# A change to a kernel

A Trainium2 kernel in Tile. Each change is traced through the code before it is run; then its result is given, and at the end why.

## The inputs

From the reference program:

~~~python
D_MODEL = 1024
BATCH = 1
SEQ = 2048
DEPTH = 1
N_MIXERS = 4
EPS = 1e-6
CONV_WIDTH = 31
HGRN_EXPAND = 128
HGRN_HEADS = D_MODEL // HGRN_EXPAND
HGRN_CHUNK = 64
POOL_WINDOWS = (2, 4, 8, 16)
POOL_GROUPS = len(POOL_WINDOWS)
POOL_DIM = D_MODEL // POOL_GROUPS
SB_HEADS = 16
SB_HEAD_DIM = D_MODEL // SB_HEADS
SB_BLOCK = 128
MOE_GROUPS = 4
MOE_EXPERTS_PER_GROUP = 8
MOE_EXPERTS = MOE_GROUPS * MOE_EXPERTS_PER_GROUP
MOE_TOP_K = 2
MOE_HIDDEN = D_MODEL // 2
MOE_BLOCK = 128
kernel_name = "hybrid_interleaved_conv_hgrn2_pool_stickbreak_hmoe"
_drawn_inputs = setup_inputs
def setup_inputs(seed: int = 0) -> dict:
    key = jax.random.key(seed)
    ks = iter(jax.random.split(key, 40))
    def nrm(shape, scale):
        return jax.random.normal(next(ks), shape, jnp.float32) * scale
    D = D_MODEL
    NA, NB, NC, ND = (_n_layers_of(m) for m in range(N_MIXERS))
    inv = D ** -0.5
    E, F = MOE_EXPERTS, MOE_HIDDEN
    return {
        "x": nrm((BATCH, SEQ, D), 1.0),
        "c": nrm((BATCH, D), 1.0),
        "ada_w": nrm((DEPTH, D, 6 * D), 0.5 * inv),
        "ada_b": nrm((DEPTH, 6 * D), 0.02),
        "norm_mix_g": 1.0 + nrm((DEPTH, D), 0.05),
        "norm_ffn_g": 1.0 + nrm((DEPTH, D), 0.05),
        "final_g": 1.0 + nrm((D,), 0.05),
        "conv_w_in": nrm((NA, D, 2 * D), inv),
        "conv_b_in": nrm((NA, 2 * D), 0.02),
        "conv_w_dw": nrm((NA, CONV_WIDTH, D), CONV_WIDTH ** -0.5),
        "conv_b_dw": nrm((NA, D), 0.02),
        "conv_ln_g": 1.0 + nrm((NA, D), 0.05),
        "conv_ln_b": nrm((NA, D), 0.02),
        "conv_w_out": nrm((NA, D, D), inv),
        "hgrn_w_in": nrm((NB, D, 4 * D), inv),
        "hgrn_lb_logits": nrm((DEPTH, D), 0.5),
        "hgrn_norm_g": 1.0 + nrm((NB, D), 0.05),
        "hgrn_w_out": nrm((NB, D, D), inv),
        "pool_w": nrm((NC, POOL_GROUPS, POOL_DIM, POOL_DIM), POOL_DIM ** -0.5),
        "pool_b": nrm((NC, D), 0.02),
        "pool_scale": 1.0 + nrm((NC, D), 0.1),
        "sb_w_qkv": nrm((ND, D, 3 * D), inv),
        "sb_w_out": nrm((ND, D, D), inv),
        "moe_w_rg": nrm((DEPTH, D, MOE_GROUPS), inv),
        "moe_b_rg": nrm((DEPTH, MOE_GROUPS), 0.01),
        "moe_w_re": nrm((DEPTH, D, E), inv),
        "moe_b_re": nrm((DEPTH, E), 0.01),
        "moe_w_gate": nrm((DEPTH, E, D, F), inv),
        "moe_w_up": nrm((DEPTH, E, D, F), inv),
        "moe_w_down": nrm((DEPTH, E, F, D), F ** -0.5),
    }
def setup_inputs(seed=0):
    import zlib
    import numpy as np
    out = dict(_drawn_inputs(seed))
    spreads = {}
    factors = {'ada_b': 2.886,
     'norm_mix_g': 4.592,
     'norm_ffn_g': 3.051,
     'conv_b_in': 8.0,
     'conv_b_dw': 7.935,
     'conv_ln_g': 4.365,
     'conv_ln_b': 8.0,
     'moe_b_rg': 8.0,
     'moe_b_re': 8.0}
    for name, (base, spread) in spreads.items():
        noise = np.random.default_rng([zlib.crc32(name.encode()), seed]).standard_normal(out[name].shape)
        drawn = base * np.exp(spread * noise) if base else spread * noise
        out[name] = __import__('jax').numpy.asarray(drawn.astype(out[name].dtype))
    for name, factor in factors.items():
        out[name] = (out[name] * factor).astype(out[name].dtype)
    return out
~~~

## The kernel

This version passes the check below. Parts that the changes do not touch are left out, as marked.

~~~python
import math
from contextlib import ExitStack
import concourse.bass as bass
import concourse.tile as tile
from concourse import mybir
from concourse._compat import with_exitstack
from concourse.bass import ds
F32 = mybir.dt.float32
F16 = mybir.dt.float16
F32R = mybir.dt.float32r
BF16 = mybir.dt.bfloat16
I32 = mybir.dt.int32
U32 = mybir.dt.uint32
AF = mybir.ActivationFunctionType
OP = mybir.AluOpType
AX = mybir.AxisListType
PSUM = bass.MemoryType.PSUM
DRAM = bass.MemoryType.DRAM
P = 128
T = 2048
D = 1024
KD = D // P
F = 512
KF = F // P
E = 32
OUT_ROWS = T + P
G = 4
EG = 8
NT = T // P
CH = 512
N = [512, 512, 512, 512]
NCH = len(N)
NS = NCH * KD
PIECES = [(c, 0, n) for c, n in enumerate(N)]
PIECES[-1:] = [(len(N) - 1, h * N[-1] // 2, N[-1] // 2) for h in range(2)]
T0 = [sum(N[:c]) for c in range(NCH)]
TPC = [n // P for n in N]
W = 31
HALO = W - 1
EPS = 1e-6
PROFILE = ([(3, 32), (3, 0), (2, 64), (2, 32), (2, 0), (1, 64), (1, 64)] + [(1, 32)] * 6 + [(1, 0)] * 9
           + [(0, 64)] * 8 + [(0, 32)] * 2)
EARLY = 2
EREST = PROFILE[0][1]
NEARLY = EARLY * 128 + EREST
NRB = T // P
NOV = T * 2 // P + E
def order():
    small = [p for p in range(E) if not PROFILE[p][0]]
    large = [p for p in range(E) if PROFILE[p][0] and p != LATE]
    steps, ahead = [], AHEAD
    def add(p, b):
        nonlocal ahead
        steps.append((p, b))
        rows = 128 if b >= 0 else PROFILE[p][1]
        ahead += {128: 17.0, 64: 11.5, 32: 6.5}[rows] - 3.0
    while large or small:
        p = None
        if large and (ahead <= 0 or not small or 0 in large):
            p = large.pop(0 if ahead <= LARGE or 0 in large or len(large) < 2 else -1)
        elif small:
            add(small[0], -1)
            ahead -= 17.5
            small.pop(0)
            continue
        n, r = PROFILE[p]
        for b in ([-1] if r else []) + [*range(n)]:
            if b > 0 and (p or b >= EARLY):
                while small and ahead > 0:
                    add(small.pop(0), -1)
                    ahead -= 17.5
            add(p, b)
        ahead -= 17.5
        if not p:
            ahead = AHEAD
    return steps + [(LATE, b) for b in range(PROFILE[LATE][0])]
LATE = 1
assert PROFILE[LATE][1] == 0
AHEAD, LARGE = 0.0, -5.0
ORDER = order()
RAWB, HLB = 5, 12
FIRSTL = 1
LASTU = 600
MOE_URGENT = 600
TAPS = [[(0, 18)] * 3 + [(2, 13)] * 5, [(2, 14)] * KD, [(1, 16)] * KD, [(2, 14)] * 5 + [(4, 7)] * 3]
MAXQ = max(q for t in TAPS for q, _ in t)
RW = CH + 4 * (MAXQ - 1)
WPB, WRB, UPB = 8, 1, 4
TMPB = {"nT": 1, "yo": 1, "acc2": 2, "prod": 3}
BANKS = {"po": 1, "pa": 1, "pg": 1, "tr": 2, "lg": 1, "acc": 1, "out": 1}
LAG_DW, LAG_LN, LAG_OUT = 1, 2, 3
DELAY = 2
AFT = (3, 4)
FIRST_AFTER = 2
URGENT = 1500
COLS = {}
_n = 0
for _name, _w in (("adab", 48), ("gm", KD), ("gf", KD), ("b_in", 16), ("b_dw", KD),
                  ("ln_g", KD), ("ln_b", KD), ("w_dw", KD * W), ("w_pe", KD * 4 * MAXQ), ("w_r", KD * 36), ("prof", 3)):
    COLS[_name] = (_n, _n + _w)
    _n += _w
NCOLS = _n
class Ring:
    def __init__(s, pool, name, n, *a):
        s.pools, s.next = [pool(f"{name}{i}", 1, *a) for i in range(n)], 0
    def tile(s, shape, dt, name):
        s.next += 1
        return s.pools[(s.next - 1) % len(s.pools)].tile(shape, dt, tag="t", name=name)
@with_exitstack
def moe_kernel(ctx, tc, x, cols, cvec, ada, fing, w_in, w_out, b_r, wgu, wd, out):
    nc = tc.nc
    V, S, Q = nc.vector, nc.scalar, nc.gpsimd
    const = ctx.enter_context(tc.tile_pool(name="const", bufs=1, reuse_waits="tile"))
    dram = ctx.enter_context(tc.tile_pool(name="dram", bufs=1, space=DRAM))
    x2acc = dram.tile([T + P, D], F32, name="x2acc")
    x1n_d = dram.tile([T, D], F32, name="x1n_d")
    wi_d = dram.tile([2, KD, 2, P, 4 * 256], F32, name="wi_d")
    wo_d = dram.tile([2, KD, P, D], F32, name="wo_d")
    g2_d = dram.tile([1, D], F32, name="g2_d")
    u_d = dram.tile([KD, P, HALO + T], F32, name="u_d")
    tab_d = dram.tile([E * P * NRB, 3], I32, name="tab_d")
    ov_d = dram.tile([NOV, 3], I32, name="ov_d")
    tabv = tab_d[:].rearrange("(e o b) c -> e o b c", o=P, b=NRB)
    p1 = ExitStack()
    def ct(shape, dt=F32, name=None):
        return const.tile(shape, dt, name=name)
    colt = ct([P, NCOLS], name="colt")
    with tc.high_priority(offset=3 * URGENT):
        nc.sync.dma_start(colt[:], cols)
    def col(name):
        a, b = COLS[name]
        return colt[:, a:b]
    ident = ct([P, P], name="ident")
    ones_f = ct([E, P], name="ones_f")
    prof = col("prof")[:E, :]
    upper = ct([P, P], BF16, name="upper")
    ones_bf = ct([P, P], BF16, name="ones_bf")
    iota_row = ct([P, P], name="iota_row")
    eps_t = ct([P, 1], name="eps_t")
    mhalf = ct([P, 8], name="mhalf")
    pcol = ct([P, 1], name="pcol")
    V.memset(eps_t[:], EPS)
    V.memset(mhalf[:], -0.5)
    V.memset(ones_bf[:], 1.0)
    Q.iota(iota_row[:], pattern=[[1, P]], base=0, channel_multiplier=0,
           allow_small_or_imprecise_dtypes=True)
    Q.iota(pcol[:], pattern=[[0, 1]], base=0, channel_multiplier=1,
           allow_small_or_imprecise_dtypes=True)
    V.tensor_scalar(ident[:], iota_row[:], pcol[:], None, op0=OP.is_equal)
    V.tensor_scalar(upper[:], iota_row[:], pcol[:], None, op0=OP.is_gt)
# ... lines 151 to 172 left out
    def pool(name, bufs=1, stack=None, **kw):
        return (stack or p1).enter_context(tc.tile_pool(name=name, bufs=bufs, reuse_waits="tile", **kw))
# ... lines 175 to 194 left out
    wr2 = c1.tile([P, KD, 64], F32, name="wr2")
    two = c1.tile([P, 36], F32, name="two")
    V.tensor_tensor(two[:], ident[:, :36], ident[:, 64:100], op=OP.add)
    halo = c0.tile([P, KD, HALO], F32, name="halo")
    V.memset(halo[:], 0.0)
    ent = c2.tile([P, NT, 2, 3], I32, name="ent")
    Q.iota(ent[:].rearrange("p i q c -> p i (q c)"), pattern=[[P, NT], [0, 6]], base=0, channel_multiplier=1)
    ini = c0.tile([P, NRB, 3], I32, name="ini")
    V.memset(ini[:].bitcast(F32), 0.0)
    Q.iota(ini[:, :, 1], pattern=[[0, NRB]], base=T, channel_multiplier=1)
    ebase = c2.tile([P, E], F32, name="ebase")
    V.tensor_scalar(ebase[:], iota_row[:, :E], float(P * NRB), None, op0=OP.mult)
    euler = c2.tile([P, 4 * (G + 1)], F32, name="euler")
    V.memset(euler[:], math.e)
    def urgent(offset=URGENT):
        return tc.high_priority(offset=offset)
    def group(name, slot):
        return grp[slot].tile([P, 4, D], F32, tag="grp", name=name)
    def bank(tag, name):
        return ps[tag].tile([P, 512], F32, tag=tag, name=name)
    def tmp(tag, name, shape=(P, 512), dt=F32):
        return sp[tag].tile(list(shape), dt, tag=tag, name=name)
    def raw(name, early):
        pool, tag = (zp, "zz") if early else (wr, name)
        return pool.tile([P, D], F32, tag=tag, name=name)
    def rsqrt(dst, src, n, scale, tag="ms"):
        m = sm.tile([P, 4], F32, tag=tag, name="ms")
        V.tensor_scalar(m[:, :n], src, scale, EPS, op0=OP.mult, op1=OP.add)
        Q.tensor_tensor(dst, m[:, :n], mhalf[:, :n], op=OP.pow)
    cb = wr.tile([P, D], F32, tag="cb", name="cb")
    with urgent(2 * URGENT):
        nc.sync.dma_start(cb[:], cvec.to_broadcast([P, D]))
        S.activation(cb[:], cb[:], AF.Silu)
    def mod_block(b, early):
        with urgent():
            r = raw("adar", True) if early else wp.tile([P, D], F32, tag="w", name="adar")
            nc.sync.dma_start(r[:], ada[b])
            V.scalar_tensor_tensor(r[:], r[:], 1.0, cb[:], op0=OP.mult, op1=OP.mult, accum_out=modc[:, b:b + 1])
            V.tensor_tensor(modc[:, b:b + 1], modc[:, b:b + 1], col("adab")[:, b:b + 1], op=OP.add)
    hT = {}
    def prep_load(c):
        xs = group("xs", c == 1)
        t0 = T0[c] // P
        if c == 1:
            with tc.issue_after(u_stores[2].ins):
                nc.sync.dma_start(xs[:, :TPC[c], :], x[T0[c]:T0[c] + N[c], :].rearrange("(i p) d -> p i d", p=P))
        elif c == 0:
            for i in range(TPC[c]):
                nc.sync.dma_start(xs[:, i, :], x[(t0 + i) * P:(t0 + i + 1) * P, :])
        else:
            nc.sync.dma_start(xs[:, :TPC[c], :], x[T0[c]:T0[c] + N[c], :].rearrange("(i p) d -> p i d", p=P))
        return xs
    def prep_norm(c, xs):
        with urgent():
            ss = sm.tile([P, 4], F32, tag="ss", name="ss")
            rs = sm.tile([P, 4], F32, tag="rs", name="rs")
            for i in range(TPC[c]):
                junk = tmp("nT", "junk", (P, D), BF16)
                S.activation(junk[:], xs[:, i, :], AF.Square, accum_out=ss[:, i:i + 1])
            rsqrt(rs[:, :TPC[c]], ss[:, :TPC[c]], TPC[c], 1.0 / D)
            for i in range(TPC[c]):
                S.activation(xs[:, i, :], xs[:, i, :], AF.Copy, scale=rs[:, i:i + 1])
    def parts(a):
        return a.rearrange("p (i q) -> p i q", q=P)
    def split(v, h, l):
        S.activation(h, v, AF.Copy)
        V.tensor_tensor(l, v, h.bitcast(F32), op=OP.subtract)
    def prep_tr(c, xs, k):
        with urgent():
            n = N[c]
            pb = bank("tr", "xT")
            for i in range(TPC[c]):
                nc.tensor.transpose(pb[:, i * P:(i + 1) * P], xs[:, i, k * P:(k + 1) * P], ident[:])
            h = hp[f"hh{k}"].tile([P, CH], F32R, name="hh", tag="h")
            l = hp[f"hl{k}"].tile([P, CH], F32R, name="hl", tag="h")
            v = xs[:, :TPC[c], k * P:(k + 1) * P]
            S.activation(v, parts(pb[:, :n]), AF.Identity, bias=modc[:, k:k + 1], scale=A1[:, k:k + 1])
            split(v, parts(h[:, :n]), parts(l[:, :n]))
            hT[k] = (h, l)
    def w_unit(c, src, dst, priority=1500):
        with urgent(priority):
            h = wp.tile([P, D], F32R, tag="w", name="wh")
            l = wp.tile([P, D], F32R, tag="w", name="wl")
            if c == 0:
                r = raw("wraw", src.tensor.name == w_in.tensor.name)
                nc.sync.dma_start(r[:], src)
                S.activation(h[:], r[:], AF.Copy)
                V.tensor_tensor(l[:], r[:], h[:].bitcast(F32), op=OP.subtract)
                nc.scalar.dma_start(dst[0], h[:].bitcast(F32))
                nc.scalar.dma_start(dst[1], l[:].bitcast(F32))
            else:
                nc.sync.dma_start(h[:].bitcast(F32), dst[0])
                nc.sync.dma_start(l[:].bitcast(F32), dst[1])
            return h, l
    def gemm(po, w, xx, n):
        for k in range(KD):
            xh, xl = xx[k]
            wh, wl = (w[m][:, k * P:(k + 1) * P] if len(w) == 2 else w[2 * m + k // 4][:, k % 4 * P:(k % 4 + 1) * P]
                      for m in range(2))
            nc.tensor.matmul(po[:, :n], wh, xh[:, :n], start=(k == 0), stop=False)
            nc.tensor.matmul(po[:, :n], wh, xl[:, :n], start=False, stop=False)
            nc.tensor.matmul(po[:, :n], wl, xh[:, :n], start=False, stop=(k == KD - 1))
    def w_last(j):
        if j < KD // 2:
            return w_unit(NCH - 1, None, (wo_d[0, j], wo_d[1, j]), 1)
        w = []
        for m, tag in enumerate(("hh", "hl")):
            for h in range(2):
                t = hp[f"{tag}{2 * j + h - KD}"].tile([P, CH], F32R, name="wlast", tag="h")
                nc.sync.dma_start(t[:].bitcast(F32), wo_d[m, j][:, h * 512:(h + 1) * 512])
                w.append(t)
        return w
    u_stores = {}
    def conv_in(c, j):
        n = N[c]
        u = up.tile([P, HALO + CH], F32, tag="u", name="u")
        uv = u[:, HALO:HALO + n]
        pg = bank("pg", "pg")
        gemm(pg, w_unit(c, w_in[j, 1], (wi_d[0, j, 1], wi_d[1, j, 1])), hT, n)
        with urgent():
            V.tensor_copy(u[:, :HALO], halo[:, j, :])
            S.activation(uv, pg[:, :n], AF.Tanh, bias=bh[:, 8 + j:9 + j], scale=0.5)
        pa = bank("pa", "pa")
        gemm(pa, w_unit(c, w_in[j, 0], (wi_d[0, j, 0], wi_d[1, j, 0])), hT, n)
        with urgent():
            S.activation(pa[:, :n], pa[:, :n], AF.Identity, bias=bh[:, j:j + 1], scale=0.5)
            V.scalar_tensor_tensor(uv, uv, 1.0, pa[:, :n], op0=OP.add, op1=OP.mult)
            u_stores[c * KD + j] = nc.sync.dma_start(u_d[j][:, HALO + T0[c]:HALO + T0[c] + n], u[:, HALO:HALO + n])
            if c + 1 < NCH:
                V.tensor_copy(halo[:, j, :], u[:, n:HALO + n])
        return u
    d32 = sm.tile([P, 32], F32, tag="d32", name="d32", bufs=1)
    V.tensor_copy(d32[:], ident[:, 0:32])
    for g in range(1, 4):
        V.tensor_tensor(d32[:], d32[:], ident[:, 32 * g:32 * g + 32], op=OP.add)
    shw = [P, 4 * MAXQ, 32]
    nc.scalar.dma_start(u_d[:, :, :HALO].rearrange("j p w -> p j w"), halo[:])
    rows = {}
    def pe_taps(c, j, acc):
        n = N[c]
        nq = TAPS[c][j][0]
        rw = n + 4 * (nq - 1)
        if c * KD + j == NS - 1:
            last = group("R", 0)[:].rearrange("p i d -> p (i d)")
            R = last[:, 4 * (D - RW):].rearrange("p (g w) -> p g w", g=4)
            Wd = last[:, 4 * (D - RW) - 128 * MAXQ:4 * (D - RW)].rearrange("p (q c) -> p q c", c=32)
        else:
            R = rp.tile([P, 4, RW], F32, tag="R", name="R")
            Wd = wdp.tile(shw, F32, tag="Wd", name="Wd")
        wj = col("w_pe")[:, j * 4 * MAXQ:(j + 1) * 4 * MAXQ]
        with urgent():
            Q.tensor_tensor(Wd[:, :, :], d32[:, None, :].to_broadcast(shw), wj[:, :, None].to_broadcast(shw), op=OP.mult)
            for s in range(4):
                rows[c * KD + j] = nc.sync.dma_start(R[32 * s:32 * s + 32, :, :rw],
                                  u_d[j][:, T0[c] + s:T0[c] + s + rw].rearrange("(g c) w -> c g w", g=4))
        for q in range(nq):
            for g in range(4):
                nc.tensor.matmul(acc[32 * g:32 * g + 32, :n], Wd[:, g * MAXQ + q, :],
                                 R[:, g, 4 * q:4 * q + n], start=(q == 0), stop=(q == nq - 1),
                                 tile_position=(0, 32 * g))
    def dw(c, j, u):
        n = N[c]
        wdw = col("w_dw")[:, j * W:(j + 1) * W]
        acc = None
        if TAPS[c][j][0]:
            acc = bank("pg" if c * KD + j == NS - 1 else "acc", "acc")
            pe_taps(c, j, acc)
        t0 = 4 * TAPS[c][j][0]
        t1 = t0 + TAPS[c][j][1]
        acc2 = tmp("acc2", "acc2")
        first = None
        for m, k in enumerate(range(t1, W)):
            pr = tmp("prod", "prod")
            S.activation(pr[:, :n], u[:, k:k + n], AF.Copy, scale=wdw[:, k:k + 1])
            if m == 0:
                first = pr
            elif m == 1:
                Q.tensor_tensor(acc2[:, :n], first[:, :n], pr[:, :n], op=OP.add)
            else:
                Q.tensor_tensor(acc2[:, :n], acc2[:, :n], pr[:, :n], op=OP.add)
        y = yp.tile([P, 512], F32, tag="y", name="y")
        with urgent(URGENT // 2):
            k = t0
            if acc is None:
                V.tensor_scalar(y[:, :n], u[:, k:k + n], wdw[:, k:k + 1], None, op0=OP.mult)
            else:
                V.scalar_tensor_tensor(y[:, :n], u[:, k:k + n], wdw[:, k:k + 1], acc[:, :n], op0=OP.mult, op1=OP.add)
        for k in range(t0 + 1, t1):
            V.scalar_tensor_tensor(y[:, :n], u[:, k:k + n], wdw[:, k:k + 1], y[:, :n], op0=OP.mult, op1=OP.add)
        V.scalar_tensor_tensor(y[:, :n], y[:, :n], col("b_dw")[:, j:j + 1], acc2[:, :n], op0=OP.add, op1=OP.add)
        return y
    def shared(c, kind, make):
        if (c, kind) not in kept:
            kept[c, kind] = make()
        return kept[c, kind]
    kept = {}
    def layer_norm(c, o, n, ys):
        with urgent():
            i0, ni = o // P, n // P
            mv = sm.tile([P, 4, 2], F32, tag="mv", name="mv")
            t = shared(c, "t", lambda: group("t", 0))
            for i in range(i0, i0 + ni):
                st = sm.tile([P, 2, 6], F32, tag="st", name="st")
# ... lines 398 to 406 left out
                rstd = sm.tile([P, 1], F32, tag="rstd", name="rstd")
                nmr = sm.tile([P, 1], F32, tag="nmr", name="nmr")
# ... lines 409 to 412 left out
            for k in range(KD):
# ... lines 414 to 416 left out
                zz = shared(c, f"z{k}", lambda: zp.tile([P, 2, CH], F32R, tag="zz", name="zz"))
# ... lines 418 to 422 left out
    def conv_out_load(c, o, n):
        if (c, o, n) == PIECES[-2]:
            xr = xq.tile([P, n // P, D], F32, name="xr")[:]
        else:
            xr = group("xr", 1)[:, :n // P, :]
        for i in range(n // P):
            nc.sync.dma_start(xr[:, i, :], x[T0[c] + o + i * P:T0[c] + o + (i + 1) * P, :])
        return xr, bank("lg" if o == 0 else "acc", "lg")
    def conv_out(c, o, n, j, z, xr, lg):
        end = c == NCH - 1
        w = wlast[j] if end else w_unit(c, w_out[j], (wo_d[0, j], wo_d[1, j]))
        po = bank("pa" if end and j % 2 else "po", "po")
        gemm(po, w, z, n)
        with urgent():
            yo = tmp("prod" if end else "yo", "yo")
            S.activation(yo[:, :n], po[:, :n], AF.Copy, scale=modc[:, 16 + j:17 + j])
# ... lines 439 to 442 left out
            V.tensor_tensor(xv, pb[:, :n].rearrange("p (i d) -> p i d", d=P), xv, op=OP.add)
            pb = bank("pg" if end else "out", "nT")
            for i in range(n // P):
                nc.tensor.transpose(pb[:, i * P:(i + 1) * P], xr[:, i, j * P:(j + 1) * P], ident[:])
# ... lines 447 to 451 left out
    def finish(c, o, n, xr, lg):
# ... lines 453 to 455 left out
        ss = sm.tile([P, 4], F32, tag="ss", name="ss2")
        rs = sm.tile([P, 4], F32, tag="rs", name="rs2")
# ... lines 458 to 464 left out
        L = sm.tile([P, 4, 36], F32, tag="L", name="L")
# ... lines 466 to 474 left out
    def router_bank(c, o):
        return "acc" if c == NCH - 2 else "tr" if (c, o) == PIECES[-2][:2] else "out"
    def first_max(dst, src, mx, n, w):
        shp = [P, n, w]
        V.tensor_tensor(dst, src, mx[:, :, None].to_broadcast(shp), op=OP.is_equal)
        V.tensor_tensor(dst, dst, desc[:, None, EG - w:].to_broadcast(shp), op=OP.mult)
        m = sm.tile([P, 4], F32, tag="fm", name="fm")
        V.tensor_reduce(m[:, :n], dst, axis=AX.X, op=OP.max)
        V.tensor_tensor(dst, dst, m[:, :n, None].to_broadcast(shp), op=OP.is_equal)
    def routing(c, o, nt, L):
        n = nt // P
        L = L[:, :n, :]
        def st(shape, name, dt=F32):
            return rt4.tile(shape, dt, name=name, tag=name) if n == 4 else sm.tile(shape, dt, tag=name + "2", name=name, bufs=1)
# ... lines 489 to 504 left out
        M = st([P, 2, n, E], "M", BF16)
# ... lines 506 to 512 left out
    def routing_end(c, o, n, L, st, vals, M, Ms):
# ... lines 514 to 516 left out
        for i in range(n):
            sl = slice(i * E, (i + 1) * E)
            nc.tensor.matmul(pk[:, sl], upper[:], Ms[:, i, :], start=True, stop=False)
            cp = sm.tile([P, E], BF16, tag="cp", name="cp")
            V.tensor_copy(cp[:], Cpre[:])
            nc.tensor.matmul(pk[:, sl], ones_bf[:], cp[:], start=False, stop=True)
            V.tensor_tensor(Cpre[:], Cpre[:], Ms[:, i, :], op=OP.add)
        w = st([P, 2, 2, n, E], "w")
# ... lines 525 to 548 left out
        for i in range(n):
            for q in range(2):
                d = Q.indirect_dma_start(out=tab_d[:, :], out_offset=bass.IndirectOffsetOnAxis(ap=hi[:, q, i:i + 1].bitcast(U32), axis=0),
                                         in_=ent[:, i0 + i, q, :], in_offset=None).ins
                end = len(writes) == 2 * n - 1
                for w in writes:
                    if end:
                        tc.add_manual_dep(d, w.name, sync, reason="all of the table's entries")
                    else:
                        tc.declare_no_dep(d, w.name, reason="other places of the table")
                if writes and not end:
                    tc.add_manual_dep(d, table_end[0].name, sync, reason="the table as it was")
# ... lines 561 to 563 left out
    def first_expert():
        with urgent():
            pc = bank("acc", "pcs")
            nc.tensor.matmul(pc[:, :E], ones_bf[:], Cpre[:], start=True, stop=True)
            k = sm.tile([P, 2, E], F32, tag="fk", name="fk", bufs=1)
            V.scalar_tensor_tensor(k[:, 0], pc[:, :E], float(E), iota_row[:, :E], op0=OP.mult, op1=OP.subtract)
            V.tensor_reduce(e0[:, 0:1], k[:, 0], axis=AX.X, op=OP.max)
            V.tensor_scalar(oh0[:], k[:, 0], e0[:, 0:1], None, op0=OP.is_equal)
            V.tensor_tensor(k[:, 1], oh0[:], iota_row[:, :E], op=OP.mult)
            V.tensor_reduce(e0[:, 1:2], k[:, 1], axis=AX.X, op=OP.add)
            V.tensor_copy(E0[:], e0[0:1, 1:2])
    def first_rows():
        with urgent():
            pc = bank("acc", "pcs")
            nc.tensor.matmul(pc[:, :E], ones_bf[:], Cpre[:], start=True, stop=True)
            k = sm.tile([P, 2, E], F32, tag="fk", name="fk", bufs=1)
            V.tensor_tensor(k[:, 0], oh0[:], pc[:, :E], op=OP.mult)
            V.tensor_reduce(e0[:, 0:1], k[:, 0], axis=AX.X, op=OP.add)
            d = sm.tile([P, 1 + EARLY], F32, tag="fd", name="fd", bufs=1)
            for b in range((NEARLY + P - 1) // P):
                V.tensor_scalar(d[:, 1:2], pcol[:], e0[:, 0:1], float(b * P), op0=OP.add, op1=OP.add)
                V.tensor_scalar(d[:, 1:2], d[:, 1:2], float(NEARLY), None, op0=OP.is_lt)
                V.scalar_tensor_tensor(Cpre[:], oh0[:], d[:, 1:2], Cpre[:], op0=OP.mult, op1=OP.add)
            e = nc.sync.value_load(E0[0:1, 0:1], min_val=0, max_val=E - 1)
            ft = ep.tile([P, EARLY, 3], I32, name="fte")
            nc.sync.dma_start(ft[:], tabv[ds(e, 1), :, 0:EARLY, :].rearrange("e o b c -> (e o) b c"))
            rt = ep.tile([P, 3], I32, name="rte")
            small_rows(rt, e, EARLY, EREST)
            for b in range(-1, EARLY):
                m = P // EREST if b < 0 else 1
                t = rt if b < 0 else ft[:, b, :]
                xg = ep.tile([P, D // m], F32, name=f"xge{b + 1}")
                Q.indirect_dma_start(out=xg[:], out_offset=None, in_=x1n_d[:T0[-1], :].rearrange("t (m n) -> (t m) n", m=m),
                                     in_offset=bass.IndirectOffsetOnAxis(ap=t[:, 0:1].bitcast(U32), axis=0))
                early[b] = (t, xg)
            return e
    early = {}
    table_end = [None]
    sync = mybir.DependencyInfo(mybir.DependencyClass.Sync, mybir.DependencyReason.DATA)
    def small_rows(rt, e, b, rest):
        m = P // rest
        for g in range(m):
            nc.sync.dma_start(rt[g * rest:(g + 1) * rest, :], tabv[ds(e, 1), 0:rest, b, :].rearrange("e o c -> (e o) c"))
        V.tensor_scalar(rt[:, 0:2], rt[:, 0:2], float(m), pgrp[m][:], op0=OP.mult, op1=OP.add)
    wrv = col("w_r").rearrange("p (k n) -> p k n", k=KD)
    def mod_A2():
        V.scalar_tensor_tensor(A2[:], modc[:, 32:40], 1.0, col("gf"), op0=OP.add, op1=OP.mult)
        V.memset(wr2[:], 0.0)
        V.tensor_tensor(wr2[:, :, :36], wrv, A2[:, :, None].to_broadcast([P, KD, 36]), op=OP.mult)
    def mod_end():
        pc = bank("out", "pc")
        row = sm.tile([1, 2, 36], F32, tag="brt", name="brt", bufs=1)
        nc.sync.dma_start(row[:, 0], b_r)
        for k in range(KD):
            nc.tensor.matmul(pc[:1, :36], modc[:, 24 + k:25 + k], wrv[:, k, :], start=(k == 0), stop=(k == KD - 1))
        V.tensor_tensor(row[:, 1], pc[:1, :36], row[:, 0], op=OP.add)
        pc = bank("out", "pcb")
        nc.tensor.matmul(pc[:, :36], ones_f[0:1, :], row[:, 1], start=True, stop=True)
        V.tensor_copy(cst[:], pc[:, :36])
    def mod_g2():
        pb = bank("out", "g2t")
        nc.tensor.transpose(pb[:KD, :P], modc[:, 40:48], ident[:])
        g2 = sm.tile([KD, P], F32, tag="g2r", name="g2r", bufs=1)
        V.tensor_copy(g2[:], pb[:KD, :P])
        nc.scalar.dma_start(g2_d[:].rearrange("o (k p) -> (o k) p", p=P), g2[:])
        zt = tmp("yo", "zt")
        V.memset(zt[:], 0.0)
        for h in range(2):
            nc.scalar.dma_start(x2acc[T:T + P, h * 512:(h + 1) * 512], zt[:])
            nc.scalar.dma_start(out[T:T + P, h * 512:(h + 1) * 512], zt[:])
    with urgent(2 * URGENT):
        xs = prep_load(0)
    prep_norm(0, xs)
    for k in range(KD):
        mod_block(8 + k, True)
        mod_block(k, False)
        V.scalar_tensor_tensor(A1[:, k:k + 1], modc[:, 8 + k:9 + k], 1.0, col("gm")[:, k:k + 1],
                               op0=OP.add, op1=OP.mult)
        prep_tr(0, xs, k)
    mods = list(range(16, 24)) + list(range(32, 40)) + list(range(24, 32)) + list(range(40, 48))
    us, ys, zs, outs, ends = {}, {}, {}, {}, []
    done = 0
    def begin(piece):
        c, o, n = piece
        zs[piece] = layer_norm(c, o, n, [ys[c * KD + k] for k in range(KD)])
        outs[piece] = conv_out_load(c, o, n)
    def part(piece, j):
        conv_out(*piece, j, zs[piece], *outs[piece])
        if j == KD - 1:
            return routing(*piece, finish(*piece, *outs[piece]))
    for s in range(NS + LAG_OUT):
        c, j = divmod(s, KD)
        if s < NS:
            us[s] = conv_in(c, j)
            if c + 1 < NCH:
                if j == 4:
                    xs = prep_load(c + 1)
                    if c == 0:
                        with tc.issue_after(u_stores[4].ins):
                            table_end[0] = nc.sync.dma_start(tab_d[:].rearrange("(e o b) c -> o e (b c)", o=P, b=NRB),
                                              ini[:].rearrange("p b c -> p (b c)")[:, None, :].to_broadcast([P, E, NRB * 3])).ins
                if j == 5:
                    prep_norm(c + 1, xs)
                if j == KD - 1:
                    for k in range(KD):
                        prep_tr(c + 1, xs, k)
        for t in (range(s - LAG_DW, s - LAG_DW + 1) if s < NS else range(max(s - LAG_DW, 0), NS) if s == NS else ()):
            if 0 <= t < NS:
                ys[t] = dw(t // KD, t % KD, us[t])
        cl, jl = divmod(s - LAG_LN, KD)
        if 1 <= cl < NCH and jl == 0:
            begin(PIECES[cl - 1])
        co, jo = divmod(s - LAG_OUT, KD)
        if 1 <= co < NCH:
            ends.append((s + DELAY, part(PIECES[co - 1], jo)))
        while ends and (ends[0][0] <= s or s == NS + LAG_OUT - 1):
            f = ends.pop(0)[1]
            if f:
                f()
                done += 1
                if done == FIRST_AFTER:
                    first_expert()
        for _ in range(2 if s < KD else 1 if s >= LAG_OUT + KD - 1 else 0):
            if mods:
                mod_block(mods.pop(0), s < KD)
                if not mods:
                    mod_g2()
        if s == KD:
            mod_A2()
        if s == LAG_OUT + 2 * KD - 2:
            with urgent():
                mod_end()
    right.close()
    ep = ctx.enter_context(tc.tile_pool(name="ep", bufs=1, side="right", reuse_waits="tile"))
    xq = pool("xq", side="right")
    with tc.issue_after(rows[NS - 2].ins), tc.issue_after(rows[NS - 1].ins):
        wlast = [w_last(j) for j in range(KD)]
    g2t = {m: ep.tile([P, D // m], F32, name=f"g2t{m}") for m in (1, 2, 4)}
    for m in g2t:
        w, n = P // m, D // m
        for q in range(m):
            nc.sync.dma_start(g2t[m][q * w:(q + 1) * w, :], g2_d[0:1, q * n:(q + 1) * n].to_broadcast([w, n]))
    first = first_rows()
    for piece in PIECES[NCH - 1:]:
        begin(piece)
    for piece in PIECES[NCH - 1:]:
        for j in range(KD):
            f = part(piece, j)
        spare = f()
    p1.close()
    Ei = ct([1, E], I32, name="Ei")
    n_ovt = ct([1, 1], I32, name="n_ovt")
    p2 = ExitStack()
    tb = p2.enter_context(tc.tile_pool(name="tb", bufs=1, reuse_waits="tile"))
    def tt(shape, name, dt=F32):
        return tb.tile(shape, dt, name=name)
    used = [0]
    def pst(shape, name):
        used[0] += shape[1]
        return spare[:shape[0], used[0] - shape[1]:used[0]]
    io = iota_row[:E, :E]
    with tc.high_priority(offset=URGENT):
        pc = pst([E, E + 1], "pcnt")
        nc.tensor.matmul(pc[:, :E], ones_bf[:, :E], Cpre[:], start=True, stop=True)
        counts = nc.tensor.matmul(pc[:, E:], Cpre[:], ones_bf[:, 0:1], start=True, stop=True)
        cnt = tt([E, E + 1], "cnt")
        V.tensor_copy(cnt[:], pc)
        key = tt([E, E + 1], "key")
        V.scalar_tensor_tensor(key[:, :E], cnt[:, :E], float(E), io, op0=OP.mult, op1=OP.subtract)
        V.scalar_tensor_tensor(key[:, E:], cnt[:, E:], float(E), pcol[:E, :], op0=OP.mult, op1=OP.subtract)
        is0 = tt([E, 1], "is0")
        V.tensor_scalar(is0[:], pcol[:E, :], e0[:E, 1:2], None, op0=OP.is_equal)
        V.scalar_tensor_tensor(key[:, :E], oh0[:E, :], float(2 ** 19), key[:, :E], op0=OP.mult, op1=OP.add)
        V.scalar_tensor_tensor(key[:, E:], is0[:], float(2 ** 19), key[:, E:], op0=OP.mult, op1=OP.add)
        comp = tt([E, E], "comp", BF16)
        V.tensor_scalar(comp[:], key[:, :E], key[:, E:], None, op0=OP.is_lt)
        pp = pst([E, E], "ppos")
        nc.tensor.matmul(pp, ones_bf[:E, :E], comp[:], start=True, stop=True)
        PM = tt([E, E], "PM")
        V.tensor_scalar(PM[:], pp, pcol[:E, :], None, op0=OP.is_equal)
        pw = tt([E, 2, E], "pw")
        V.tensor_tensor(pw[:, 1, :], PM[:], io, op=OP.mult)
        V.tensor_tensor(pw[:, 0, :], PM[:], cnt[:, :E], op=OP.mult)
        ce = tt([E, 2], "ce")
        V.tensor_reduce(ce[:], pw[:], axis=AX.X, op=OP.add)
        pe = pst([1, E], "pe")
        sorted_ = nc.tensor.matmul(pe, ce[:, 1:2], ident[:E, :E], start=True, stop=True)
        V.tensor_copy(Ei[:], pe)
    nfull, cap, rest = (prof[:, q:q + 1] for q in range(3))
    nov = tt([E, 3], "nov")
    novi = tt([E, 1], "novi", I32)
    novb = tt([E, 1], "novb", BF16)
    V.tensor_scalar(nov[:, 0:1], ce[:, 0:1], float(P - 1), None, op0=OP.add)
    V.tensor_copy(novi[:], nov[:, 0:1])
    V.tensor_scalar(novi[:], novi[:], 7, None, op0=OP.arith_shift_right)
    V.tensor_copy(nov[:, 0:1], novi[:])
    V.tensor_tensor(nov[:, 0:1], nov[:, 0:1], nfull, op=OP.subtract)
    V.scalar_tensor_tensor(nov[:, 0:1], ce[:, 0:1], cap, nov[:, 0:1], op0=OP.is_gt, op1=OP.mult)
# ... lines 762 to 795 left out
    ps_g = p3.enter_context(tc.tile_pool(name="ps_g", bufs=3, space=PSUM, reuse_waits="tile"))
    ps_x = p3.enter_context(tc.tile_pool(name="ps_x", bufs=3, space=PSUM, reuse_waits="tile"))
    ps_d = p3.enter_context(tc.tile_pool(name="ps_d", bufs=2, space=PSUM, reuse_waits="tile"))
    es, tix = {0: first}, {}
    loads, scattered = [], []
    def number(p):
        if p not in es:
            with tc.issue_after(loads[-1].ins):
                es[p] = nc.sync.value_load(Ei[0:1, p:p + 1], min_val=0, max_val=E - 1)
        return es[p]
    def load_table(p):
        nf, rest = PROFILE[p]
        ft = rt = None
        if nf:
            ft = xr.tile([P, 4, 3], I32, tag="ft", name="ft", bufs=4)
# ... lines 811 to 817 left out
        if p and rest:
            rt = xr.tile([P, 3], I32, tag="rt", name="rt", bufs=4)
            small_rows(rt, number(p), nf, rest)
        tix[p] = ft, rt
    def load_expert(p, tiles=range(6)):
        e = number(p)
        raws, parts = ws.setdefault(p, ([], []))
        for n in tiles:
            src, o = (wgu, n * 2048) if n < 4 else (wd, (n - 4) * 2048)
            r = rw.tile([P, 2048], F32, tag="raw", name="wraw")
            with tc.high_priority(offset=0 if len(ws) > 1 else 3 * URGENT):
                loads.append(nc.sync.dma_start(r[:], src[ds(e, 1), :, o:o + 2048].rearrange("o p n -> (o p) n")))
            raws.append((r,))
            if p is not None and PROFILE[p][0]:
                h = hl[2 * n].tile([P, 2048], F32R, tag="hl", name="wh")
                l = hl[2 * n + 1].tile([P, 2048], F32R, tag="hl", name="wl")
                for q in range(2):
                    o = slice(q * 1024, (q + 1) * 1024)
                    S.activation(h[:, o], r[:, o], AF.Copy)
                    (Q if len(ws) == 1 and n % 3 == 2 else V).tensor_tensor(l[:, o], r[:, o], h[:, o].bitcast(F32), op=OP.subtract)
                parts.append((h, l))
    class Step:
        def __init__(s, p, b, m, split=None):
            s.p, s.b, s.m, s.split = p, b, m, m == 1 if split is None else split
            s.w = P // m
            s.n = D // m
        def entry(s, t):
            s.gi, s.si, s.gate = (t[:, q:q + 1].bitcast(F32 if q == 2 else U32) for q in range(3))
        def gather(s):
            if s.p == 0 and s.b in early:
                t, s.xg = early[s.b]
                s.entry(t)
                return
            if s.p not in tix:
                load_table(s.p)
            ft, rt = tix[s.p]
            t = ft[:, s.b, :] if s.split else rt
            s.entry(t)
            s.fetch()
        def fetch(s):
            s.xg = xg.tile([P, D], F32, name="xg")
            Q.indirect_dma_start(out=s.xg[:, :s.n], out_offset=None, in_=x1n_d[:].rearrange("t (m n) -> (t m) n", m=s.m),
                                 in_offset=bass.IndirectOffsetOnAxis(ap=s.gi, axis=0))
        def x_tr(s):
            m, nk = s.m, KD // s.m
            s.xh = xt.tile([P, KD, P], F32R if s.split else F32, tag="xh", name="xh")
            if s.split:
                s.xl = xt.tile([P, KD, P], F32R, tag="xl", name="xl")
            for k0 in range(0, nk, 4):
                nq = min(4, nk)
                ps = ps_x.tile([P, 4, P], F32, tag="x", name="psx")
# ... lines 869 to 876 left out
                else:
                    v = ps[:, :nq, :].rearrange("p q (g t) -> p q g t", g=m)
                    shp = [P, nq, m, s.w]
                    def pk(a):
                        return a.rearrange("p (g q) -> p q g", g=m)[:, :, :, None].to_broadcast(shp)
                    V.tensor_tensor(v, v, pk(A2[:]), op=OP.mult)
                    dst = s.xh[:, sl, :].rearrange("p q (g t) -> p q g t", g=m)
                    V.tensor_tensor(dst, v, pk(modc[:, 24:32]), op=OP.add)
                if m == 1:
                    S.activation(s.xh[:, sl, :], ps[:, :nq, :], AF.Copy)
# ... lines 887 to 904 left out
        def gate_up(s, ks):
            if 0 in ks:
                s.pg = [ps_g.tile([P, 512], F32, tag="g", name="pg") for _ in range(2 if s.m == 1 else 1)]
            parts = (s.xh, s.xl) if s.split else (s.xh,)
            for k in ks:
                s.products(s.pg, parts, ws[s.p][s.split][k // 2], k, KD, k == 0, k == KD - 1)
        def act(s):
            s.hid = xp.tile([P, F], F32, tag="sg", name="sg")
            w = min(2, 4 // s.m)
            for i, ps in enumerate(s.pg):
                v = ps[:, :w * 256].rearrange("p (q a n) -> p q a n", a=2, n=P)
                o = s.hid[:, i * 256:i * 256 + w * P].rearrange("p (q n) -> p q n", n=P)
                S.activation(o, v[:, :, 0, :], AF.Silu)
                V.scalar_tensor_tensor(o, v[:, :, 1, :], s.gate, o, op0=OP.mult, op1=OP.mult)
        def hid_tr(s):
            nk = KF // s.m
            ps = ps_x.tile([P, KF, P], F32, tag="x", name="psh")
            for q in range(nk):
                nc.tensor.transpose(ps[:, q, :], s.hid[:, q * P:(q + 1) * P], ident[:])
            s.hh = xp.tile([P, KF, P], F32R if s.split else F32, tag="hh", name="hidh")
            S.activation(s.hh[:, :nk, :], ps[:, :nk, :], AF.Copy)
            if s.split:
                s.hlo = xp.tile([P, KF, P], F32R, tag="hlo", name="hidl")
                V.tensor_tensor(s.hlo[:, :nk, :], ps[:, :nk, :], s.hh[:, :nk, :].bitcast(F32), op=OP.subtract)
        def down(s):
            ys = xp.tile([P, D], F32, tag="ys", name="ys")
            n = min(512, s.n)
            outs = [ps_d.tile([P, 512], F32, tag="d", name="pd") for _ in range(2 if s.m == 1 else 1)]
# ... lines 933 to 944 left out
        def norm(s):
            xa = xg.tile([P, D], F32, name="xa")
            at = bass.IndirectOffsetOnAxis(ap=s.si, axis=0)
            Q.indirect_dma_start(out=xa[:], out_offset=None, in_=x2acc[:, :], in_offset=at)
            V.tensor_tensor(s.ys[:], s.ys[:], xa[:], op=OP.add)
            final(xa[:], s.ys[:])
            d = Q.indirect_dma_start(out=out[:, :], out_offset=at, in_=xa[:], in_offset=None)
            for o in scattered:
                tc.declare_no_dep(d.ins, o.ins.name, reason="other rows")
            scattered.append(d)
# ... lines 955 to 958 left out
    def start(s):
        if s.p not in ws:
            load_expert(s.p)
        with tc.high_priority(offset=MOE_URGENT):
            s.x_tr()
    def ahead(n):
        if n < len(steps):
            with tc.high_priority(offset=MOE_URGENT):
                steps[n].gather()
    def further_blocks():
        n_ov = nc.values_load(n_ovt[0:1, 0:1], min_val=0, max_val=NOV)
        with tc.For_i(0, n_ov, 1) as i:
            et = xr.tile([1, 3], I32, tag="et", name="et", bufs=1)
            nc.sync.dma_start(et[:], ov_d[ds(i, 1), :])
            thr = xr.tile([P, 1], I32, tag="thr", name="thr", bufs=1)
# ... lines 974 to 976 left out
            ix = xr.tile([P, 3], I32, tag="ix", name="ix", bufs=1)
            nc.sync.dma_start(ix[:], tabv[ds(e, 1), :, ds(eb, 1), :].rearrange("e o b c -> (e o) (b c)"))
            on = xr.tile([P, 3], F32, tag="on", name="on", bufs=1)
# ... lines 980 to 987 left out
            es[None] = e
            s = Step(None, 0, 1, False)
            s.entry(ix)
            s.fetch()
# ... lines 992 to 997 left out
    def final(dst, src):
        ss = xr.tile([P, 1], F32, tag="ss", name="ss", bufs=4)
        S.activation(dst, src, AF.Square, accum_out=ss[:])
        V.tensor_scalar(ss[:], ss[:], 1.0 / D, EPS, op0=OP.mult, op1=OP.add)
        Q.tensor_tensor(ss[:], ss[:], mhalf[:, 0:1], op=OP.pow)
        V.scalar_tensor_tensor(dst, src, ss[:], fg[:], op0=OP.mult, op1=OP.mult)
    def final_norm():
        for i in range(NT):
            t = rw.tile([P, 2048], F32, tag="raw", name="ft")
            nc.sync.dma_start(t[:, :D], x2acc[i * P:(i + 1) * P, :])
            final(t[:, D:], t[:, :D])
            nc.scalar.dma_start(out[i * P:(i + 1) * P, :], t[:, D:])
# ... lines 1010 to 1013 left out
    late = []
    for n in range(len(steps) + 1):
        s = steps[n] if n < len(steps) else None
        t = steps[n - 1] if n > 0 else None
        after = {AFT[0]: counts, AFT[1]: sorted_}
# ... lines 1019 to 1024 left out
        if s:
# ... lines 1026 to 1033 left out
            if n + 2 != new:
                ahead(n + 2)
            if n + 1 < len(steps):
                start(steps[n + 1])
        if t:
# ... lines 1039 to 1044 left out
        if s and s.p == LATE and s.b == 0:
            further_blocks()
            final_norm()
        for q in late[:-1] if n < len(steps) else list(late):
            with tc.high_priority(offset=LASTU if q is late[-1] else 0):
                q.norm()
            late.remove(q)
    p3.close()
def host_layout(inputs):
# ... lines 1054 to 1056 left out
    def colv(v):
        return v.reshape(-1, P).T
# ... lines 1059 to 1070 left out
    return {
# ... lines 1072 to 1075 left out
        "fing": c(f("final_g").reshape(1, D)),
        "w_in": c(f("conv_w_in")[0].reshape(KD, P, 2, KD, P).transpose(3, 2, 1, 0, 4).reshape(KD, 2, P, KD * P)),
        "w_out": c(f("conv_w_out")[0].reshape(KD, P, KD, P).transpose(2, 1, 0, 3).reshape(KD, P, KD * P)),
        "b_r": c(np.concatenate([f("moe_b_rg")[0], f("moe_b_re")[0]]).reshape(1, 36)),
# ... lines 1080 to 1083 left out
_INS = ["x", "cols", "cvec", "ada", "fing", "w_in", "w_out", "b_r", "wgu", "wd"]
def kernel(**inputs):
    import numpy as np
    import concourse.bacc as bacc
    from concourse.bass_utils import run_bass_kernel_spmd
    nc = bacc.Bacc("TRN2", target_bir_lowering=False, num_devices=1)
    host = host_layout(inputs)
    arrays, args = {}, []
    for name in _INS:
        a = host[name]
        arrays[f"in_{name}"] = a
        args.append(nc.dram_tensor(f"in_{name}", a.shape, mybir.dt.from_np(a.dtype), kind="ExternalInput").ap())
    out = nc.dram_tensor("out_0", (OUT_ROWS, D), F32, kind="ExternalOutput").ap()
# ... lines 1097 to 1101 left out
~~~

## The check

Each version is built for the chip and then run in the instruction-level simulator with its race detector on. The run must end, and the outputs must be finite and agree with the reference within bounds. A version can fail by a data race, a semaphore race, a deadlock, NaN or inf, wrong values, a read of memory that it has not written, or a refusal by the build. The simulator fills memory that was never written with NaN and refuses most reads of bytes that still belong to an earlier tile. Tile gives a tile its slot at its first write; tiles of one tag take their slots in the order in which the code first writes them, while other ready work may be reordered; a deadlock over slots is found when the kernel is built.

## Change 1, to the kernel above

~~~diff
--- before.py
+++ after.py
@@ -81,6 +81,8 @@
 RAWB, HLB = 5, 12
 FIRSTL = 1
 LASTU = 600
+LATER = 2
+MODS = [0] * 4 + [2] * 4 + [3, 3, 2] + [2] * 7 + [2] * 8
 MOE_URGENT = 600
 TAPS = [[(0, 18)] * 3 + [(2, 13)] * 5, [(2, 14)] * KD, [(1, 16)] * KD, [(2, 14)] * 5 + [(4, 7)] * 3]
 MAXQ = max(q for t in TAPS for q, _ in t)
@@ -271,17 +273,18 @@
             S.activation(v, parts(pb[:, :n]), AF.Identity, bias=modc[:, k:k + 1], scale=A1[:, k:k + 1])
             split(v, parts(h[:, :n]), parts(l[:, :n]))
             hT[k] = (h, l)
-    def w_unit(c, src, dst, priority=1500):
+    def w_unit(c, src, dst, priority=1500, kept=0):
         with urgent(priority):
             h = wp.tile([P, D], F32R, tag="w", name="wh")
             l = wp.tile([P, D], F32R, tag="w", name="wl")
-            if c == 0:
+            if c <= kept:
                 r = raw("wraw", src.tensor.name == w_in.tensor.name)
                 nc.sync.dma_start(r[:], src)
                 S.activation(h[:], r[:], AF.Copy)
                 V.tensor_tensor(l[:], r[:], h[:].bitcast(F32), op=OP.subtract)
-                nc.scalar.dma_start(dst[0], h[:].bitcast(F32))
-                nc.scalar.dma_start(dst[1], l[:].bitcast(F32))
+                if c == kept:
+                    nc.scalar.dma_start(dst[0], h[:].bitcast(F32))
+                    nc.scalar.dma_start(dst[1], l[:].bitcast(F32))
             else:
                 nc.sync.dma_start(h[:].bitcast(F32), dst[0])
                 nc.sync.dma_start(l[:].bitcast(F32), dst[1])
@@ -310,12 +313,12 @@
         u = up.tile([P, HALO + CH], F32, tag="u", name="u")
         uv = u[:, HALO:HALO + n]
         pg = bank("pg", "pg")
-        gemm(pg, w_unit(c, w_in[j, 1], (wi_d[0, j, 1], wi_d[1, j, 1])), hT, n)
+        gemm(pg, w_unit(c, w_in[j, 1], (wi_d[0, j, 1], wi_d[1, j, 1]), kept=j < LATER), hT, n)
         with urgent():
             V.tensor_copy(u[:, :HALO], halo[:, j, :])
             S.activation(uv, pg[:, :n], AF.Tanh, bias=bh[:, 8 + j:9 + j], scale=0.5)
         pa = bank("pa", "pa")
-        gemm(pa, w_unit(c, w_in[j, 0], (wi_d[0, j, 0], wi_d[1, j, 0])), hT, n)
+        gemm(pa, w_unit(c, w_in[j, 0], (wi_d[0, j, 0], wi_d[1, j, 0]), kept=j < LATER), hT, n)
         with urgent():
             S.activation(pa[:, :n], pa[:, :n], AF.Identity, bias=bh[:, j:j + 1], scale=0.5)
             V.scalar_tensor_tensor(uv, uv, 1.0, pa[:, :n], op0=OP.add, op1=OP.mult)
@@ -640,7 +643,7 @@
         V.scalar_tensor_tensor(A1[:, k:k + 1], modc[:, 8 + k:9 + k], 1.0, col("gm")[:, k:k + 1],
                                op0=OP.add, op1=OP.mult)
         prep_tr(0, xs, k)
-    mods = list(range(16, 24)) + list(range(32, 40)) + list(range(24, 32)) + list(range(40, 48))
+    mods = [*range(16, 24), *range(32, 40), *range(24, 32), *range(40, 48)]
     us, ys, zs, outs, ends = {}, {}, {}, {}, []
     done = 0
     def begin(piece):
@@ -683,16 +686,16 @@
                 done += 1
                 if done == FIRST_AFTER:
                     first_expert()
-        for _ in range(2 if s < KD else 1 if s >= LAG_OUT + KD - 1 else 0):
+        for _ in range(MODS[s] if s < len(MODS) else 0):
             if mods:
-                mod_block(mods.pop(0), s < KD)
+                mod_block(mods.pop(0), False)
+                if len(mods) == 16:
+                    mod_A2()
+                if len(mods) == 8:
+                    with urgent():
+                        mod_end()
                 if not mods:
                     mod_g2()
-        if s == KD:
-            mod_A2()
-        if s == LAG_OUT + 2 * KD - 2:
-            with urgent():
-                mod_end()
     right.close()
     ep = ctx.enter_context(tc.tile_pool(name="ep", bufs=1, side="right", reuse_waits="tile"))
     xq = pool("xq", side="right")
~~~

### Trace

1. The diff in order.
   - Constants: `LATER = 2` and a list `MODS`.
   - `w_unit`: gains `kept=0`; the raw branch is taken for `c <= kept`, and the two stores to `dst` only for `c == kept`. It touches pool `wp` tag "w", `raw` (`zp` tag "zz" or `wr`), and DRAM `wi_d`/`wo_d`.
   - `conv_in`: both calls pass `kept=j < LATER`.
   - `mods`: the same 32 numbers, written another way.
   - Main loop: `MODS[s]` blocks per step, always `mod_block(..., False)` (tag "w" instead of "zz"). `mod_A2` fires at 16 left, `mod_end` at 8 left, `mod_g2` at 0 left. It touches `modc`, `A2`, `wr2`, `cst`, bank "out", and tags "yo", "brt", "g2r".

2. `MODS` as a count. The list has 4+4+3+7+8 = 26 entries, so steps 26 to 34 give 0 through `if s < len(MODS) else 0`.
   - Steps 0-3 pop nothing. Steps 4-7 pop two each, 8 in all: blocks 16-23.
   - Steps 8, 9 and 10 pop 3, 3 and 2, reaching 16: blocks 32-39.
   - Steps 11-14 pop two each, reaching 24: blocks 24-31.
   - Steps 15-18 pop two each, reaching 32: blocks 40-47. The later entries meet `if mods:` with an empty list and do nothing.
   
   The tests on `len(mods)` run after each single pop, so a step of 3 cannot skip past 16 or 8. Each of the three lengths is met once.

3. Is a `modc` column read before it is written? `conv_out` reads `modc[:, 16 + j:17 + j]`. Its first call is at `divmod(s - 3, 8) = (1, 0)`, which is s = 11. Column 16 is written at s = 4 and column 23 at s = 7. This closes with four steps to spare before the first reader.

4. `mod_A2` reads `modc[:, 32:40]`. The sixteenth pop is block 39, at s = 10, and the call follows that pop directly, so all eight columns precede it. `wr2` and `A2` are then written at s = 10, where they used to be written at s = 8. The printed readers of the mixer's results start with `conv_out` at s = 11. `begin(PIECES[0])` does run earlier, at s = 10, since `divmod(10 - 2, 8) = (1, 0)`. It calls `layer_norm` and `conv_out_load`. The printed part of the latter only loads x and takes a bank; the middle of `layer_norm` is left out, but the LN of the conv output precedes any use of the ffn modulation. Lines 439-451 of `conv_out` are partly left out; whatever they take from `wr2` comes at s = 11 or later.

5. `mod_end` reads `modc[:, 24 + k:25 + k]` for k = 0..7. The 24th pop is block 31 at s = 14, so all eight are written in code before it. It writes `cst`. The old call was at s = 3 + 16 - 2 = 17, and the piece's `finish` comes with `j == KD - 1` at s = 18. Moving the writer to 14 keeps it before that reader. It also reads `wrv`, a view of `colt` loaded at the start, and `ones_f`, whose set-up is in left-out lines ahead of the loop.

6. Bank "out" has one buffer, and at s = 14 `conv_out` is half-way through piece 0. Can the matmuls of `mod_end` disturb an open accumulation? In the printed part of `conv_out` the "out" tile is `nT`, a fresh tile for each j, holding transposes. The accumulating router tile `lg` comes from `bank("lg" if o == 0 else "acc", "lg")`, another bank. `pc` and `pcb` are tiles of their own, each with `start=True` on its first matmul. By the Trainium skill's PSUM page a first_mm clears has_written bits over the one bank and its quadrants only, so `lg` keeps its sum. Since `pc` is a later tile of tag "out", Tile makes its first write wait for the release of the j = 3 tile.

7. `mod_g2` now falls at s = 18 instead of 25. It transposes `modc[:, 40:48]`, whose last column is block 47, popped just before. It takes the next "out" tile and the single "yo" tile `zt`. At s = 18 `part` has already traced the j = 7 `yo` and `finish`; the next `yo` comes at s = 19, behind `zt`. `g2_d` and row block `x2acc[T:T+P]` get their writes earlier than before; `g2t` reads `g2_d` after the loop. Nothing is read ahead of its write.

8. `w_unit` with `kept` as a bool, run by hand. Inside the function the parameter hides the dict `kept = {}`; `shared` still sees the outer dict.
   - c = 0, j = 0: `0 <= True` holds, raw load and split; `0 == True` fails, no store.
   - c = 1, j = 0 (s = 8): `1 <= True` holds, raw load again; `1 == True` holds, both halves are stored to `wi_d[0, 0, ·]` and `wi_d[1, 0, ·]`.
   - c = 2, j = 0 (s = 16): falls to the else branch and reads what s = 8 stored.
   - c = 0, j = 2: kept is False, `0 <= 0` and `0 == 0`, stored; c = 1, j = 2 reads it.
   - c = 3, j = 7: else branch, stored at s = 7.
   
   So every `wi_d` block is written before its first read, and these are tiles of a Tile DRAM pool, whose read-after-write Tile orders. `w_out` keeps `kept=0`; `w_last` passes c = 3 with `src` None and never reaches `src.tensor`.

9. Tag "zz" at s = 8 and 9. The new raw loads of c = 1, j < 2 take four "zz" tiles of [P, D] F32, 4096 bytes, the size of [P, 2, CH]. Does that collide with the long-lived `zz` of `layer_norm`? Those are first made at s = 10, so the four raws come first in the tag's order and are released after their split. Later pieces' `zz` tiles meet no raws, because c = 2 takes the else branch. No slot waits on a later one.

10. Tag "w" with WPB = 8. `mod_block(..., False)` puts one tile there between `w_unit` pairs, as the start-up loop does for blocks 0-7. Its tile is filled by one DMA, consumed by one `scalar_tensor_tensor`, and free. That consumer needs `cb`, ready from the start. At s = 14 `mod_end` holds "out" while waiting for blocks 30 and 31, whose "w" slots depend on gemms earlier in code order. Those need "pg", "pa" or "po", and none needs a later "out" tile. The `issue_after` edges all point back to earlier stores, so no cycle forms.

11. Operands: no new engine or dtype pairing. VectorE subtracts `h.bitcast(F32)` and the scalar queue stores fp32 SBUF data to fp32 DRAM, exactly the forms at c = 0. No new allocation adds SBUF or PSUM bytes.

12. The riskiest new access is the read of `wi_d[·, 0..1]`, first at c = 2 now that c = 0 no longer stores it. It is closed by `if c == kept:` holding at c = 1 with `kept` True. The next is `wr2`, written at s = 10 just before s = 11, closed by the pop count reaching exactly 16. The values computed are unchanged, so the forecast is a pass. The left-out pool sizes are the remaining doubt.

Verdict before the run: it passes the check (chance of passing: 88 in 100).

### Result

The version passed the check.

## Why change 1 passed

A near version read memory that it had not written, or went out of bounds:

~~~text
RuntimeError: Attempt to read data for sbuf tensor wr2_232 (id: 30) accessed memory that's uninitialized
~~~

From that version to this one:

~~~diff
--- before.py
+++ after.py
@@ -82,5 +82,6 @@
 FIRSTL = 1
 LASTU = 600
-MODS = [0] * 3 + [1] * 4 + [2] * 4 + [2] * 10
+LATER = 2
+MODS = [0] * 4 + [2] * 4 + [3, 3, 2] + [2] * 7 + [2] * 8
 MOE_URGENT = 600
 TAPS = [[(0, 18)] * 3 + [(2, 13)] * 5, [(2, 14)] * KD, [(1, 16)] * KD, [(2, 14)] * 5 + [(4, 7)] * 3]
@@ -273,15 +274,16 @@
             split(v, parts(h[:, :n]), parts(l[:, :n]))
             hT[k] = (h, l)
-    def w_unit(c, src, dst, priority=1500):
+    def w_unit(c, src, dst, priority=1500, kept=0):
         with urgent(priority):
             h = wp.tile([P, D], F32R, tag="w", name="wh")
             l = wp.tile([P, D], F32R, tag="w", name="wl")
-            if c == 0:
+            if c <= kept:
                 r = raw("wraw", src.tensor.name == w_in.tensor.name)
                 nc.sync.dma_start(r[:], src)
                 S.activation(h[:], r[:], AF.Copy)
                 V.tensor_tensor(l[:], r[:], h[:].bitcast(F32), op=OP.subtract)
-                nc.scalar.dma_start(dst[0], h[:].bitcast(F32))
-                nc.scalar.dma_start(dst[1], l[:].bitcast(F32))
+                if c == kept:
+                    nc.scalar.dma_start(dst[0], h[:].bitcast(F32))
+                    nc.scalar.dma_start(dst[1], l[:].bitcast(F32))
             else:
                 nc.sync.dma_start(h[:].bitcast(F32), dst[0])
@@ -312,10 +314,10 @@
         uv = u[:, HALO:HALO + n]
         pg = bank("pg", "pg")
-        gemm(pg, w_unit(c, w_in[j, 1], (wi_d[0, j, 1], wi_d[1, j, 1])), hT, n)
+        gemm(pg, w_unit(c, w_in[j, 1], (wi_d[0, j, 1], wi_d[1, j, 1]), kept=j < LATER), hT, n)
         with urgent():
             V.tensor_copy(u[:, :HALO], halo[:, j, :])
             S.activation(uv, pg[:, :n], AF.Tanh, bias=bh[:, 8 + j:9 + j], scale=0.5)
         pa = bank("pa", "pa")
-        gemm(pa, w_unit(c, w_in[j, 0], (wi_d[0, j, 0], wi_d[1, j, 0])), hT, n)
+        gemm(pa, w_unit(c, w_in[j, 0], (wi_d[0, j, 0], wi_d[1, j, 0]), kept=j < LATER), hT, n)
         with urgent():
             S.activation(pa[:, :n], pa[:, :n], AF.Identity, bias=bh[:, j:j + 1], scale=0.5)
@@ -687,5 +689,5 @@
         for _ in range(MODS[s] if s < len(MODS) else 0):
             if mods:
-                mod_block(mods.pop(0), s < KD)
+                mod_block(mods.pop(0), False)
                 if len(mods) == 16:
                     mod_A2()
~~~

The easiest break was the router weight `wr2`. `mod_A2` fills it, starting with `V.memset(wr2[:], 0.0)`, and now runs only when `len(mods) == 16`, after the sixteenth pop. The first `part`, thus the first `conv_out`, is traced at s = 11, and in each step `part` stands before the pop loop, so the sixteenth pop must fall at s = 10 or earlier. `[0] * 4 + [2] * 4 + [3, 3, 2]` gives 8 pops by s = 7, then 11, 14 and 16 at s = 8, 9 and 10: just in time.

The near version has `[0] * 3 + [1] * 4 + [2] * 4 + [2] * 10`: 4 pops by s = 6, 12 by s = 10, 14 at s = 11, 16 at s = 12. `mod_A2` is then traced a step after the first `conv_out`, and the simulator stopped with "sbuf tensor wr2_232 ... uninitialized". The reader is likely in the left-out part of `conv_out`; the message names only the tensor.

The message fits how Tile works: it tracks dependencies in traced order, so a read traced before the first write has no writer to wait for.

The moved stores also hold: for j < `LATER`, `c == kept` is true at c = 1, before c = 2 reads `wi_d`.

On a chip. No chip run of this version is shown, and a pass in the simulator leaves that open.

The trace in hindsight. The forecast was right. Step 4 decided it, with the pop count of step 2: sixteen pops at s = 10 against the first `conv_out` at s = 11, the very margin that the near version lacks. Recounted: 26 entries, lengths 16, 8 and 0 met at s = 10, 14 and 18, the old `mod_end` at 17 and the old `mod_g2` at 25. One clause of step 10 is false: not all `issue_after` edges point back to stores, since `rows[...]` and `loads[-1]` are loads; they too are traced earlier, so its finding of no cycle stands. Step 4 rested on the left-out middle of `layer_norm` and lines of `conv_out` for who reads `wr2`; step 5 on left-out lines for the reader of `cst` and the set-up of `ones_f`; step 9 on an unprinted size of `zp`. The pass settles the doubts over pool sizes and slot cycles.

To carry over. When a schedule list decides at which loop step a set-up function runs, count the cumulative pops to its trigger and compare with the step of the first reader, minding which of the two stands first inside one step.
